# A change to a kernel

A Trainium2 kernel in Tile. Each change is traced through the code before it is run; then its result is given, and at the end why.

## The inputs

From the reference program:

~~~python
D_MODEL = 1024
BATCH = 1
SEQ = 128
DEPTH = 2
DEC_BATCH = 1
DEC_SEQ = 256
PAST_LEN = 128
GRID_W = 64
ROPE_BASE = 10000.0
CONV_W = 512
CONV_K = 31
DIFF_HEADS = 4
DIFF_HD = 64
DIFF_W = DIFF_HEADS * 2 * DIFF_HD
MLA_HEADS = 8
MLA_NOPE = 64
MLA_ROPE = 32
MLA_QK = MLA_NOPE + MLA_ROPE
MLA_V = 64
MLA_Q_RANK = 384
MLA_KV_RANK = 256
MLA_W = MLA_HEADS * MLA_V
N_BRANCH = 3
D_FF = 4 * D_MODEL
IN_COLS = 2 * CONV_W + 3 * DIFF_W + MLA_Q_RANK + MLA_KV_RANK + MLA_ROPE + N_BRANCH * D_MODEL
Q_BLOCK = 128
EPS = 1e-6
kernel_name = 'hybrid_diffusion_conformer_diffattn_mla_step'
_first_inputs = setup_inputs
_narrow_inputs = setup_inputs
~~~

The reference program's inputs, by name, type and shape:

~~~text
x_prompt: float32 [1, 128, 1024]
x_sample: float32 [1, 256, 1024]
cache_diff_k: float32 [1, 2, 128, 4, 128]
cache_diff_v: float32 [1, 2, 128, 4, 128]
cache_mla_ckv: float32 [1, 2, 128, 256]
cache_mla_kpe: float32 [1, 2, 128, 32]
c: float32 [1, 1024]
c_ctx: float32 [1024]
mod_w: float32 [2, 1024, 6144]
mod_b: float32 [2, 6144]
norm1_g: float32 [2, 1024]
w_in: float32 [2, 1024, 6304]
conv_dw: float32 [2, 31, 512]
conv_b: float32 [2, 512]
conv_norm_g: float32 [2, 512]
w_conv_out: float32 [2, 512, 1024]
diff_q_norm: float32 [2, 64]
diff_k_norm: float32 [2, 64]
diff_lambda: float32 [2, 4, 64]
diff_subln: float32 [2, 128]
w_diff_out: float32 [2, 512, 1024]
mla_q_a_norm: float32 [2, 384]
mla_kv_a_norm: float32 [2, 256]
w_uq: float32 [2, 384, 768]
w_ukv: float32 [2, 256, 1024]
mla_q_norm: float32 [2, 96]
mla_k_norm: float32 [2, 96]
w_mla_out: float32 [2, 512, 1024]
w_out: float32 [2, 1024, 1024]
norm2_g: float32 [2, 1024]
w_up: float32 [2, 1024, 4096]
w_down: float32 [2, 4096, 1024]
~~~

## The kernel

This version passes the check below. Parts that the changes do not touch are left out, as marked.

~~~python
import math
from contextlib import ExitStack
import numpy as np
import concourse.bacc as bacc
import concourse.bass as bass
import concourse.tile as tile
from concourse import mybir
from concourse.bass_utils import run_bass_kernel_spmd
from concourse.masks import make_identity
F32 = mybir.dt.float32
F32R = mybir.dt.float32r
I32 = mybir.dt.int32
BF16 = mybir.dt.bfloat16
AF = mybir.ActivationFunctionType
ALU = mybir.AluOpType
AX = mybir.AxisListType
PSUM = bass.MemoryType.PSUM
P = 128
D = 1024
KD = 8
L = 2
NP = 128
NS = 256
T = NP + NS
NT = 3
NK = 512
CB = 4
CK = 31
PAD = 15
UW = PAD + NP + PAD + NS + PAD
ZW = UW - 2 * PAD
ZSEG = ((0, 0, NP), (NP + PAD, NP, NS))
ZTOK = (0, NP + PAD, 2 * NP + PAD)
DH = 4
MH = 8
FB = 32
EPS = 1e-6
GRID_W = 64
SEGS = ((0, NP, 0), (NP, T, 1))
PV = {}
_o = 0
for _n, _w in (("n1", 8), ("n2", 8), ("modb", 48), ("cb", CB), ("cg", CB), ("dw", CB * CK),
               ("qa", 3), ("kva", 2), ("dq", 1), ("sub", 1), ("mq", 1), ("mk", 1)):
    PV[_n] = (_o, _o + _w)
    _o += _w
PVW = _o
ROW = {}
_o = 0
for _n, _w in (("dq", 64), ("dk", 64), ("mqt", 32), ("mkt", 32), ("lam", 256)):
    ROW[_n] = (_o, _o + _w)
    _o += _w
ROWW = _o
RT = {"dc": (0, 64), "dsn": (64, 128), "mc": (128, 160), "msn": (160, 192)}
RTW = 192
AB = 3
MODS = ((0, 1), (2, 5), (3, 4))
def weight_pieces():
    out = []
    def add(key, name, l, nkb, cols, per):
        for i, k0 in enumerate(range(0, nkb, per)):
            out.append(((l, *key, i), name, l, range(k0, min(k0 + per, nkb)), cols))
    def r(a, n):
        return list(range(a, a + n))
    def mod(l, s):
        for p in range(KD):
            add(("mod", s, p), "mod_w", l, KD, r(1024 * MODS[s][0] + P * p, P) + r(1024 * MODS[s][1] + P * p, P), 4)
    mod(0, 0)
    for l in range(L):
        for i in range(1 if l == 0 else AB):
            add(("u", i), "w_in", l, KD, r(512 + P * i, P) + r(P * i, P), 4)
        for c in range(2):
            for i in range(3):
                add(("qkv", i, c), "w_in", l, KD, r(1024 + 512 * i + 256 * c, 256), 4)
        add(("c", 0), "w_in", l, KD, r(2560, 256), 4)
        add(("c", 1), "w_in", l, KD, r(2816, 256), 4)
        add(("c", 2), "w_in", l, KD, r(3072, 160), 4)
        for i in range(1 if l == 0 else AB, 4):
            add(("u", i), "w_in", l, KD, r(512 + P * i, P) + r(P * i, P), 4)
        for g in range(2):
            add(("uq", g), "w_uq", l, 3, r(384 * g, 384), 2)
            add(("ukv", g), "w_ukv", l, 2, r(512 * g, 512), 2)
            for i in range(4):
                add(("g", 1 + g, i), "w_in", l, KD, r(3232 + 1024 * (1 + g) + 256 * i, 256), 4)
            for i in range(4):
                n, w = (("od", "w_diff_out"), ("om", "w_mla_out"))[g]
                add((n, i), w, l, 4, r(256 * i, 256), 4)
        if l == 0:
            mod(0, 2)
            mod(0, 1)
        for i in range(4):
            add(("g", 0, i), "w_in", l, KD, r(3232 + 256 * i, 256), 4)
            add(("oc", i), "w_conv_out", l, 4, r(256 * i, 256), 4)
        for i in range(4):
            add(("wo", i), "w_out", l, KD, r(256 * i, 256), 4)
        for f in range(2):
            for i in range(8):
                add(("up", f, i), "w_up", l, KD, r(2048 * f + 256 * i, 256), 4)
            for i in range(4):
                for j, k0 in enumerate(range(16 * f, 16 * f + 16, 4)):
                    out.append(((l, "dn", f, i, j), "w_down", l, range(k0, k0 + 4), r(256 * i, 256)))
    return out
PIECES = weight_pieces()
WOFF = {}
# ... lines 104 to 107 left out
WLEN = _o
PIECE = 1024
W = {"qT": 12, "kT": 20, "s0": 4, "s": 5, "t": 4, "od": 8, "mq": 10, "mk": 10, "ms": 7.5, "mt": 1.7, "bc": 8}
ENGINES = {mybir.EngineType.PE, mybir.EngineType.Activation, mybir.EngineType.DVE}
SLOT = {"z": 400, "tmp": 400, "tmpA": 400, "x": 388}
AHEAD = 400
SLOTS = {"h": 16, "z": 5, "ot": 3, "o": 12, "cq": 10, "G": 16, "tmp": 3, "tmpA": 2, "e": 3, "eT": 2, "x": 16}
PBANKS = {"mm": 3, "sc": 2, "tw": 1, "ta": 1, "av": 1}
TE = T + 2
class Body:
    def __init__(self, ctx, tc, t):
        self.tc, self.nc, self.t = tc, tc.nc, t
        self.V, self.A, self.E = self.nc.vector, self.nc.scalar, self.nc.tensor
        self.ctx = ctx
        self.n = 0
        self.todo, self.flags, self.pre = [], set(), {}
        self.cp = ctx.enter_context(tc.tile_pool(name="cp", bufs=1))
        self.wp = ctx.enter_context(tc.tile_pool(name="wp", bufs=1))
        self.hp = ctx.enter_context(tc.tile_pool(name="hp", bufs=1))
        self.dp = ctx.enter_context(tc.tile_pool(name="dp", bufs=1, space=bass.MemoryType.DRAM))
        self.ps = ctx.enter_context(tc.tile_pool(name="ps", bufs=1, space=PSUM))
    def nm(self, s):
        self.n += 1
        return f"{s}_{self.n}"
    def tl(self, pool, shape, tag, bufs=1, dt=F32):
        return pool.tile(shape, dt, tag=tag, name=self.nm(tag), bufs=bufs)
    def slot(self, tag, w=T, dt=F32):
        t = (self.xp if tag == "x" else self.hp).tile([P, SLOT.get(tag, T)], dt, tag=tag, name=self.nm(tag), bufs=SLOTS[tag])
        return t[:, :w]
    def psum(self, tag):
        return self.ps.tile([P, 512], F32, tag=tag, name=self.nm(tag),
                            bufs=PBANKS[tag])
    def raw(self, key, pool=None):
        off, nk, nc_ = WOFF[key]
        w = self.tl(pool or self.wp, [P, PIECE], "wr", 8 if pool else 4)
        with self.tc.high_priority(AHEAD):
            self.nc.sync.dma_start(
                out=w[:, : nk * nc_],
                in_=self.t["wts"][off : off + P * nk * nc_].rearrange("(p n) -> p n", p=P),
            )
        return w, nk, nc_
    def piece(self, key):
        if key in self.pre:
            return self.pre.pop(key)
        return self.split(self.raw(key))
    def split(self, raw):
        w, nk, nc_ = raw
        n = nk * nc_
        hi = self.tl(self.wp, [P, PIECE], "wh", 4, F32R)
        lo = self.tl(self.wp, [P, PIECE], "wl", 3, F32R)
        with self.tc.high_priority(AHEAD):
            self.A.copy(hi[:, :n], w[:, :n])
            self.V.tensor_tensor(lo[:, :n], w[:, :n], hi[:, :n].bitcast(F32), ALU.subtract)
        return (hi[:, :n].rearrange("p (k c) -> p k c", k=nk),
                lo[:, :n].rearrange("p (k c) -> p k c", k=nk))
    def passes(self, ps, ah, al, bh, bl, start, stop):
        self.E.matmul(ps, ah, bh, start=start, stop=False)
        self.E.matmul(ps, ah, bl, start=False, stop=False)
        self.E.matmul(ps, al, bh, start=False, stop=stop)
    def fm(self, pss, keys, act, n=T, cols=((0, P), (P, 2 * P)), first=True, last=True, k_outer=False):
        k0, nk = 0, len(act)
        for key in keys:
# ... lines 170 to 174 left out
            for j, k in jk:
                c = slice(*cols[j])
                ah, al = act[k0 + k]
                self.passes(pss[j][: cols[j][1] - cols[j][0], :n], hi[:, k, c], lo[:, k, c], ah, al,
                            first and k0 + k == 0, last and k0 + k == nk - 1)
                yield 1
            k0 += kn
    def tm(self, pss, n, keys, acts):
        k0, nk = 0, len(acts[0])
        for key in keys:
            hi, lo = self.piece(key)
            kn = hi.shape[1]
            for ps, act in zip(pss, acts):
                for k in range(kn):
                    ah, al = act[k0 + k]
                    self.passes(ps[:, :n], ah, al, hi[:, k, :], lo[:, k, :], k0 + k == 0, k0 + k == nk - 1)
                    yield n / T
            k0 += kn
    def after(self, n, f):
        self.todo.append([n, f])
    def tick(self, w):
        for e in self.todo:
            e[0] -= w
        while self.todo and self.todo[0][0] <= 0:
            self.todo.pop(0)[1]()
    def weave(self, main, *sides):
        st = [[g, 0, None] for g in sides]
        def step(e):
            if e[2] and e[2] not in self.flags:
                return False
            d = next(e[0], StopIteration)
            if d is StopIteration:
                st.remove(e)
            else:
                e[2] = d if isinstance(d, str) else None
                e[1] = 0 if e[2] else e[1] + d
            return True
        for w in main:
            if isinstance(w, str):
                while w not in self.flags:
                    assert any([step(e) for e in list(st)]), (w, [e[2] for e in st])
                continue
            self.tick(w)
            for e in list(st):
                e[1] -= w
                while e in st and e[1] <= 0 and step(e):
                    pass
                e[1] = max(e[1], 0) if e[2] else e[1]
        while st:
            assert any([step(e) for e in list(st)]), [e[2] for e in st]
        self.tick(1 << 20)
    @staticmethod
    def finish(g):
        try:
            while True:
                next(g)
        except StopIteration as e:
            return e.value
    @staticmethod
    def tok(act, tt):
        s = slice(tt * P, tt * P + P)
        return [(h[:, s], l[:, s]) for h, l in act]
    def rsqrt(self, v, n):
        V = self.V
        h = self.tl(self.hp, [P, 48], "nwh", 2, I32)[:, :n]
        y = self.tl(self.hp, [P, 48], "nwy", 4)[:, :n]
        a = self.tl(self.hp, [P, 48], "nwa", 2)[:, :n]
        V.tensor_scalar(h, v.bitcast(I32), 1, None, op0=ALU.logical_shift_right)
        V.tensor_scalar(y.bitcast(I32), h, -1, 0x5F3759DF, op0=ALU.mult, op1=ALU.add)
        for _ in range(3):
            V.tensor_tensor(a, y, y, ALU.mult)
            V.scalar_tensor_tensor(a, a, -0.5, v, ALU.mult, ALU.mult)
            V.scalar_tensor_tensor(y, a, 1.5, y, ALU.add, ALU.mult)
        return y
    def rstd_bc(self, acc, toks):
        V = self.V
        st = self.psum("tw")
        for i, o in enumerate(toks):
            self.E.matmul(st[:, i : i + 1], acc[:, o : o + P], self.ones[:, :1], start=True, stop=True)
        v = self.tl(self.hp, [P, 4], "nwv", 2)
        V.tensor_scalar(v[:, :NT], st[:, :NT], EPS, None, op0=ALU.add)
        y = self.rsqrt(v[:, :NT], NT)
        dg = self.slot("tmp")
        for i in range(NT):
            V.tensor_scalar(dg[:, i * P : (i + 1) * P], self.ident, y[:, i : i + 1], None, op0=ALU.mult)
        yield W["bc"]
        bc = self.psum("tw")
        self.E.matmul(bc[:, :T], self.ones, dg, start=True, stop=True)
        yield 1
        return bc
    def square_acc(self, acc, src, scale, first, w=T, tag="tmp"):
        if first:
            self.A.activation(acc[:, :w], src, AF.Square, scale=scale)
        else:
            s = self.slot(tag, ZW)
            self.A.activation(s[:, :w], src, AF.Square, scale=scale)
            self.V.tensor_tensor(acc[:, :w], acc[:, :w], s[:, :w], ALU.add)
    def hl(self, tag="h", w=T):
        return self.slot(tag, w, F32R), self.slot(tag, w, F32R)
    def mod_unit(self, l, s, p, pool=None):
        V, E = self.V, self.E
        ps = self.psum("mm")
        for h in range(2):
            w, _, n = self.raw((l, "mod", s, p, h), pool)
            for j in range(4):
                E.matmul(ps[32 * j : 32 * j + 32, :256], self.cond[:, 4 * h + j, :], w[:, j * 256 : j * 256 + 256],
                         start=h == 0, stop=h == 1, tile_position=(0, 32 * j))
        m = self.tl(pool, [P, 256], "m", 5) if pool else self.slot("tmpA", 256)
        self.A.copy(m, ps[:, :256])
        def rest():
            pt = self.psum("tw")
            for i in range(2):
                E.matmul(pt[:, 2 * i : 2 * i + 2], m[:, i * P : i * P + P], self.sel, start=True, stop=True)
            for i in range(2):
                b = 8 * MODS[s][i] + p
                V.tensor_scalar(self.modT[l][:, b, :], pt[:, 2 * i : 2 * i + 2],
                                self.pv[l][:, PV["modb"][0] + b : PV["modb"][0] + b + 1], None, op0=ALU.add)
        if pool:
            return rest
        self.after(4, rest)
    def mod_block(self, l, b):
        V = self.V
        w = self.tl(self.xp, [P, D], "wm", 2)
        with self.tc.high_priority(AHEAD):
            self.nc.sync.dma_start(out=w, in_=self.t["modwT"][l - 1, b * P : b * P + P, :])
        for c in range(2):
            j = self.tl(self.xp, [P, D], "wj", 1, BF16)
            V.scalar_tensor_tensor(j, w, 1.0, self.srow[:, c, :], ALU.mult, ALU.mult,
                                   accum_out=self.modT[l][:, b, c : c + 1])
        V.tensor_scalar(self.modT[l][:, b, :], self.modT[l][:, b, :],
                        self.pv[l][:, PV["modb"][0] + b : PV["modb"][0] + b + 1], None, op0=ALU.add)
    def scale_vec(self, l, blk, gname):
        a = self.tl(self.cp, [P, KD, 2], "scv", 2)
        g = self.pv[l][:, PV[gname][0] : PV[gname][1]]
        self.V.scalar_tensor_tensor(a, self.modT[l][:, blk : blk + KD, :], 1.0,
                                    g.unsqueeze(2).to_broadcast([P, KD, 2]), ALU.add, ALU.mult)
        return a
    def norm_consts(self, l, gname, sh, sc):
        self.na = self.scale_vec(l, sc, gname)
        self.nb = self.modT[l][:, sh : sh + KD, :]
    def ahead(self, b):
        V, A = self.V, self.A
        t = self.slot("tmp", TE)
        for s, e, c in SEGS:
            V.tensor_scalar(t[:, s:e], self.x[b][:, s:e], self.na[:, b, c : c + 1], None, op0=ALU.mult)
        V.tensor_copy(t[:, T:TE], self.nb[:, b, :])
        hi, lo = self.hl("x", TE)
        A.copy(hi, t)
        V.tensor_tensor(lo, t, hi.bitcast(F32), ALU.subtract)
        return hi, lo
    def norm_block(self, b, bc):
        g = self.norm_steps(b, bc)
        next(g)
        return next(g)
    def norm_steps(self, b, bc):
        hi, lo = self.hl()
        t = self.slot("tmpA")
        for s, e, c in SEGS:
            self.V.scalar_tensor_tensor(t[:, s:e], self.x[b][:, s:e], self.na[:, b, c : c + 1],
                                        bc[:, s:e], ALU.mult, ALU.mult)
            self.A.activation(hi[:, s:e], t[:, s:e], AF.Identity, bias=self.nb[:, b, c : c + 1], scale=1.0)
        yield
        for s, e, c in SEGS:
            self.V.scalar_tensor_tensor(lo[:, s:e], t[:, s:e], self.nb[:, b, c : c + 1], hi[:, s:e].bitcast(F32),
                                        ALU.add, ALU.subtract)
        yield hi, lo
    def rstd_sb(self, ahead=AHEAD):
        r = self.slot("G")
        with self.tc.high_priority(ahead):
            bc = self.finish(self.rstd_bc(self.acc, (0, P, 2 * P)))
            self.A.copy(r, bc[:, :T])
        return r
    def g_tile(self):
        return self.slot("G")
    def residual(self, l, ps, b, gate, ahead, sq):
        x = self.x[b]
        for s, e, c in SEGS:
            self.V.scalar_tensor_tensor(x[:, s:e], ps[:, s:e], self.modT[l][:, gate + b, c : c + 1],
                                        x[:, s:e], ALU.mult, ALU.add)
        if ahead:
            self.ah.append(self.ahead(b))
        if sq:
            if b == 0:
                self.acc = self.slot("z", ZW)
            self.square_acc(self.acc, x, 1.0 / 32.0, b == 0)
    def setup(self):
        nc, t, V = self.nc, self.t, self.V
        sp = ExitStack()
        self.sp = sp.enter_context(self.tc.tile_pool(name="sp", bufs=1))
        self.sp_close = sp.close
        craw = self.tl(self.cp, [P, KD, 2], "craw")
        self.cond = self.tl(self.cp, [P, KD, 32], "cond")
        th = self.tl(self.cp, [P, KD, 2], "cth")
        with self.tc.high_priority(1 << 16):
            nc.scalar.dma_start(out=craw, in_=t["cond"])
            V.memset(self.cond, 0.0)
            self.A.activation(th, craw, AF.Tanh, scale=0.5)
            V.tensor_scalar(th, th, 0.5, 0.5, op0=ALU.mult, op1=ALU.add)
            V.tensor_tensor(self.cond[:, :, 0:2], th, craw, ALU.mult)
        self.pv, self.modT = [], []
        for l in range(L):
            pv = self.tl(self.cp, [P, PVW], f"pv{l}")
            nc.gpsimd.dma_start(out=pv, in_=t["pv"][l])
            self.pv.append(pv)
            self.modT.append(self.tl(self.cp, [P, 48, 2], f"modT{l}"))
        self.x = [self.slot("G") for _ in range(KD)]
        self.xd = self.dp.tile([P, KD, T], F32, name="xd")
        self.ident = self.tl(self.cp, [P, P], "ident")
        make_identity(nc, self.ident)
        self.sel = self.tl(self.cp, [P, 2], "sel")
        V.tensor_reduce(self.sel, self.ident.rearrange("p (j c) -> p c j", j=4)[:, 0:2, :], AX.X, ALU.add)
        self.ones = self.tl(self.cp, [P, P], "ones")
        V.memset(self.ones, 1.0)
        self.rt = self.tl(self.cp, [P, 2, RTW], "rt")
        nc.gpsimd.dma_start(out=self.rt, in_=t["rope"])
        self.u = self.tl(self.cp, [P, CB, UW], "u")
        V.memset(self.u, 0.0)
    def cond_rows(self):
        self.srow = self.tl(self.xp, [P, 2, D], "srow")
        self.nc.gpsimd.dma_start(out=self.srow, in_=self.t["condrow"].partition_broadcast(P))
        for c in range(2):
            for i in range(0, D, 256):
                th = self.slot("tmp", 256)
                v = self.srow[:, c, i : i + 256]
                self.A.activation(th, v, AF.Tanh, scale=0.5)
                self.V.tensor_scalar(th, th, 0.5, 0.5, op0=ALU.mult, op1=ALU.add)
                self.V.tensor_tensor(v, th, v, ALU.mult)
    def layer_consts(self, l):
        V, nc = self.V, self.nc
        row = self.tl(self.cp, [P, ROWW], "row")
        nc.gpsimd.dma_start(out=row, in_=self.t["row"][l].partition_broadcast(P))
        self.rowt = row
        def r(n):
            return row[:, ROW[n][0] : ROW[n][1]]
        def fold(cn, sn, gain, w):
            c = self.rt[:, :, RT[cn][0] : RT[cn][1]]
            s = self.rt[:, :, RT[sn][0] : RT[sn][1]]
            cg = self.tl(self.cp, [P, 2, w], "cg" + gain)
            sg = self.tl(self.cp, [P, 2, w], "sg" + gain)
            g = r(gain)
            V.tensor_tensor(cg, c, g.unsqueeze(1).to_broadcast([P, 2, w]), ALU.mult)
            q = w // 4
            g4 = g.rearrange("p (a h j) -> p a h j", a=2, h=2)
# ... lines 418 to 426 left out
        lp = r("lam").rearrange("p (f d) -> p f d", f=4)
        pr = self.tl(self.cp, [P, 2, 64], "lpr")
        V.tensor_tensor(pr, lp[:, 0:4:2, :], lp[:, 1:4:2, :], ALU.mult)
        s = self.tl(self.cp, [P, 2], "lsum")
        V.tensor_reduce(s, pr, AX.X, ALU.add)
        self.A.activation(s, s, AF.Exp)
        li = 0.8 - 0.6 * math.exp(-0.3 * l)
        self.neglam = self.tl(self.cp, [P, 1], "neglam")
        V.tensor_tensor(self.neglam, s[:, 1:2], s[:, 0:1], ALU.subtract)
        V.tensor_scalar(self.neglam, self.neglam, -li, None, op0=ALU.add)
        self.sub = self.tl(self.cp, [P, 1], "sub")
        a, b = PV["sub"]
        V.tensor_scalar(self.sub, self.pv[l][:, a:b], 1.0 - li, None, op0=ALU.mult)
        self.dw = self.tl(self.cp, [P, CB * CK], "dwh")
        a, b = PV["dw"]
        V.tensor_scalar(self.dw, self.pv[l][:, a:b], 0.5, None, op0=ALU.mult)
        self.cgh = self.tl(self.cp, [P, CB], "cgh")
        a, b = PV["cg"]
        V.tensor_scalar(self.cgh, self.pv[l][:, a:b], 0.5, None, op0=ALU.mult)
    def rope(self, x, tab, n, w):
        V = self.V
        cg, sg = tab
        q = w // 4
        def half(a, k):
            return a.rearrange("p n (a h j) -> p n a h j", a=2, h=2)[:, :, :, k, :]
        for i in range(2):
            tm = self.slot("tmp", n * w).rearrange("p (n w) -> p n w", n=n)
            for h in range(2):
                V.tensor_tensor(half(tm, h), half(x[:, i], 1 - h),
                                sg[:, i, :].rearrange("p (a h j) -> p a h j", a=2, h=2)[:, :, h, :]
                                .unsqueeze(1).to_broadcast([P, n, 2, q]), ALU.mult)
            V.tensor_tensor(x[:, i], x[:, i], cg[:, i, :].unsqueeze(1).to_broadcast([P, n, w]), ALU.mult)
            V.tensor_tensor(x[:, i], x[:, i], tm, ALU.add)
    def sumsq(self, dst, src, scale, n, d, tag="tmp"):
        s = self.slot(tag, ZW)[:, : n * d].rearrange("p (n d) -> p n d", d=d)
        self.A.activation(s, src, AF.Square, scale=scale)
        self.V.tensor_reduce(dst, s, AX.X, ALU.add)
    def qkv(self, l, h, c):
        V, A, t = self.V, self.A, self.t
        d = self.d[c]
        v = self.tl(self.ap, [P, 4, 256], "v", 3)
        cs = slice(256 * c, 256 * c + 256)
        self.nc.gpsimd.dma_start(out=v[:, 3, :], in_=t["cv"][l][:, cs])
        d["v"] = v
        for i in range(3):
# ... lines 472 to 494 left out
            else:
                xf = xs.rearrange("p t (n d) -> p (t n) d", d=64)
                V.tensor_tensor(xf, xf, y.unsqueeze(2).to_broadcast([P, NT * 4, 64]), ALU.mult)
                dk = self.rowt[:, ROW["dk"][0] : ROW["dk"][1]]
                V.tensor_tensor(x4[:, 0], x4[:, 0], dk.unsqueeze(1).to_broadcast([P, 4, 64]), ALU.mult)
                self.nc.scalar.dma_start(out=t["nk"][l][:, cs], in_=xs[:, 0, :])
                self.rope(x4[:, 1:3], self.tab["dk"], 4, 64)
            d["qk"[i]] = xs
            self.flags.add(f"{'qk'[i]}{c}")
    def qkv_T(self, l, c):
        A, E = self.A, self.E
        d = self.d[c]
        for i in range(2):
# ... lines 508 to 515 left out
            for hh in range(2):
                pt = self.psum("tw")
                for j in range(NT):
                    E.transpose(pt[:, j * P : j * P + P], xs[:, j, hh * P : hh * P + P], self.ident)
                if i == 0:
                    a, b = PV["dq"]
                    A.activation(dst[:, hh, 0:P], pt[:, 0:P], AF.Identity, scale=self.pv[l][:, a:b])
                    A.copy(dst[:, hh, P:T], pt[:, P:T])
                else:
                    A.copy(dst[:, hh, 0:T], pt[:, :T])
                yield 2
        self.flags.add(f"kT{c}")
    def cproj(self, l, h):
        V, A = self.V, self.A
# ... lines 530 to 532 left out
        for i in range(3):
# ... lines 534 to 536 left out
            for j, ps in enumerate(pss):
                b = 2 * i + j
                if b < 3:
                    hi = self.slot("cq", T, F32R)
                    lo = self.slot("cq", T, F32R)
                    g = self.pv[l][:, PV["qa"][0] + b : PV["qa"][0] + b + 1]
                    A.activation(hi, ps[:, :T], AF.Identity, scale=g)
                    V.scalar_tensor_tensor(lo, ps[:, :T], g, hi.bitcast(F32), ALU.mult, ALU.subtract)
# ... lines 545 to 555 left out
    def cproj_norms(self, l):
        V, A, E, t = self.V, self.A, self.E, self.t
# ... lines 558 to 560 left out
        for i in range(NT):
            E.matmul(st[:, i : i + 1], self.accq[:, i * P : i * P + P], self.ones[:, :1], start=True, stop=True)
        self.cqe = self.tl(self.ap, [P, NT], "cqe", 1)
        V.tensor_scalar(self.cqe, st[:, :NT], EPS, EPS, op0=ALU.add, op1=ALU.mult)
# ... lines 565 to 567 left out
        cc = self.slot("tmp", 256).rearrange("p (b t) -> p b t", b=2)
        self.nc.sync.dma_start(out=cc, in_=t["cckvT"][l])
        ch = self.tl(self.ap, [P, 2, P], "cch", 1, F32R)
        cl = self.tl(self.ap, [P, 2, P], "ccl", 1, F32R)
# ... lines 572 to 575 left out
        for b in range(2):
            x = self.hold[b]
            g = self.pv[l][:, PV["kva"][0] + b : PV["kva"][0] + b + 1]
            V.scalar_tensor_tensor(x, x, g, bc[:, :T], ALU.mult, ALU.mult)
            self.nc.scalar.dma_start(out=t["nckv"][l][:, b, :], in_=x[:, 0:P])
# ... lines 581 to 585 left out
        yield 4
        pt = self.psum("tw")
        for i in range(NT):
            E.transpose(pt[:, i * P : i * P + 96], self.kx[0:96, i * P : i * P + P], self.ident[0:96, 0:96])
        kss = self.tl(self.ap, [P, 4], "kss", 1)
        pe = self.tl(self.ap, [P, 4, 32], "pe", 1)
        self.nc.sync.dma_start(out=pe[:, 3, :], in_=t["cpe"][l])
        V.tensor_copy(pe[:, 0:3, :], pt[:, :T].rearrange("p (t d) -> p t d", t=NT)[:, :, 64:96])
        self.nc.scalar.dma_start(out=t["npe"][l], in_=pe[:, 0, :])
        sq = self.slot("tmp", P).rearrange("p (t d) -> p t d", t=4)
        V.tensor_tensor(sq, pe, pe, ALU.mult)
        V.tensor_reduce(kss, sq, AX.X, ALU.add)
        V.tensor_scalar(kss, kss, 1.0 / 96.0, EPS, op0=ALU.mult, op1=ALU.add)
        mkt = self.rowt[:, ROW["mkt"][0] : ROW["mkt"][1]]
# ... lines 600 to 602 left out
        V.tensor_copy(pg[:, 1:3, :], pe[:, 1:3, :])
        self.rope(pg[:, 1:3, :].unsqueeze(2), self.tab["mkt"], 1, 32)
        self.kpe, self.kss = pg, kss
        self.flags.add("ckv")
    def softmax2(self, q, k, tt, k0, n, scale, s1):
        V, A, E = self.V, self.A, self.E
        nm = self.tl(self.ap, [P, 2], "nm", 4)
        qs = slice(tt * P, tt * P + P)
        ks = slice(k0, k0 + n)
        if n <= 256 and q[0].shape[0] > 64:
            sc = self.psum("sc")
            parts = [sc[:, c * n : c * n + n] for c in range(2)]
            for c in range(2):
                E.matmul(parts[c], q[c][:, qs], k[c][:, ks], start=True, stop=True)
            V.tensor_reduce(nm, sc[:, : 2 * n].rearrange("p (c k) -> p c k", c=2), AX.X, ALU.max, negate=True)
        else:
            parts = []
            for c in range(2):
                sc = self.psum("sc")
                E.matmul(sc[:, :n], q[c][:, qs], k[c][:, ks], start=True, stop=True)
                V.tensor_reduce(nm[:, c : c + 1], sc[:, :n], AX.X, ALU.max, negate=True)
                parts.append(sc[:, :n])
        V.tensor_tensor(nm, nm, scale, ALU.mult)
# ... lines 626 to 632 left out
    def weightsT(self, e, n):
        pt = self.psum("ta")
        for j in range(0, n, P):
            self.E.transpose(pt[:, j : j + P], e[:, j : j + P], self.ident)
        eT = self.slot("eT")
        self.A.copy(eT[:, :n], pt[:, :n])
        return eT
    def to_fm(self, o, gain):
        V, A, E = self.V, self.A, self.E
        pt = self.psum("ta")
        for tt in range(NT):
            E.transpose(pt[:, tt * P : tt * P + P], o[:, tt, :], self.ident)
        hi = self.slot("o", T, F32R)
        lo = self.slot("o", T, F32R)
        if gain is None:
            A.copy(hi, pt[:, :T])
            V.tensor_tensor(lo, pt[:, :T], hi.bitcast(F32), ALU.subtract)
        else:
            A.activation(hi, pt[:, :T], AF.Identity, scale=gain)
            V.scalar_tensor_tensor(lo, pt[:, :T], gain, hi.bitcast(F32), ALU.mult, ALU.subtract)
        return hi, lo
    def diff_attention(self, c):
        V, A, E = self.V, self.A, self.E
# ... lines 656 to 658 left out
        o = [self.slot("ot").rearrange("p (t e) -> p t e", t=NT) for _ in range(2)]
        units = [(tt, hd) for tt in range(NT) for hd in range(2)]
        st, av = {}, None
        def scores(tt, hd):
# ... lines 663 to 705 left out
    def mla_q(self, l, g):
        V, A = self.V, self.A
# ... lines 708 to 728 left out
    def mla_kv(self, l, g):
        V, A = self.V, self.A
# ... lines 731 to 734 left out
        for pr in range(2):
# ... lines 736 to 753 left out
            k8 = kr.rearrange("p i n d -> p (i n) d")
            V.tensor_tensor(k8[:, :, 0:64], k8[:, :, 0:64], y.unsqueeze(2).to_broadcast([P, 8, 64]), ALU.mult)
            V.tensor_tensor(kr[:, :, :, 64:96], self.kpe[:, 2 * pr : 2 * pr + 2, :].unsqueeze(2).to_broadcast([P, 2, 4, 32]),
                            y.rearrange("p (i n) -> p i n", i=2).unsqueeze(3).to_broadcast([P, 2, 4, 32]), ALU.mult)
            ks.append(kr)
        self.m[g].update(ks=ks, vm=vm)
        self.flags.add(f"mk{g}")
    def mla_T(self, l, g):
        A, E = self.A, self.E
# ... lines 763 to 768 left out
        for hh in range(4):
            pt = self.psum("tw")
            for tt in range(NT):
                E.transpose(pt[0:96, tt * P : tt * P + P], m["x4"][:, tt, hh, :], self.ident)
            A.activation(qs[hh // 2][0:96, hh % 2, :], pt[0:96, :T], AF.Identity,
                         scale=self.pv[l][0:96, PV["mq"][0] : PV["mq"][1]])
            if hh < 3:
                yield 2
# ... lines 777 to 780 left out
        for pr in range(2):
            kT = self.tl(self.ap, [P, 2, NK], "kT", 3)
            for i in range(2):
                hh = 2 * pr + i
                pt = self.psum("tw")
                for tt in range(4):
                    E.transpose(pt[0:96, tt * P : tt * P + P], m["ks"][tt // 2][:, tt % 2, hh, :], self.ident)
                A.activation(kT[0:96, i, :], pt[0:96, :], AF.Identity,
                             scale=self.pv[l][0:96, PV["mk"][0] : PV["mk"][1]])
                yield 2
            m["pairs"].append((qs[pr], kT))
        self.flags.add(f"mkT{g}")
    def mla_attention(self, g):
        V, A, E = self.V, self.A, self.E
        yield f"mkT{g}"
        pairs, vm, qsc = (self.m[g][n] for n in ("pairs", "vm", "qsc"))
        for pr, (qT, kT) in enumerate(pairs):
            o = self.slot("ot").rearrange("p (t e) -> p t e", t=NT)
            for tt in range(NT):
# ... lines 800 to 816 left out
                V.tensor_tensor(o[:, tt, :].rearrange("p (h e) -> p h e", h=2),
                                av[:, :P].rearrange("p (h e) -> p h e", h=2),
                                r.unsqueeze(2).to_broadcast([P, 2, 64]), ALU.mult)
            yield 2
            if g == 1:
# ... lines 822 to 826 left out
    def conv_in(self, l, b, act, rstd=None):
        V, A = self.V, self.A
# ... lines 829 to 835 left out
        else:
            bias = self.tl(self.cp, [P, 4], "ubias")
            V.tensor_scalar(bias[:, 0:2], pg[:, T:TE], 0.5, None, op0=ALU.mult)
            V.tensor_tensor(th, pg[:, :T], rstd, ALU.mult)
# ... lines 840 to 852 left out
    def conv(self, l):
        z = [self.slot("z", ZW) for _ in range(CB)]
        cb = PV["cb"][0]
        acc = self.slot("z", ZW)
        for b in range(CB):
            self.V.tensor_scalar(z[b], self.u[:, b, 0:ZW], self.dw[:, b * CK : b * CK + 1],
                                 self.pv[l][:, cb + b : cb + b + 1], op0=ALU.mult, op1=ALU.add)
            for k in range(1, CK):
                self.V.scalar_tensor_tensor(z[b], self.u[:, b, k : k + ZW],
                                            self.dw[:, b * CK + k : b * CK + k + 1], z[b], ALU.mult, ALU.add)
            self.square_acc(acc, z[b], 512 ** -0.5, b == 0, ZW, "tmpA")
        self.z, self.zacc = z, acc
    def conv_norm(self):
        V, A = self.V, self.A
# ... lines 867 to 883 left out
    def gate(self, l, br, i, h):
        out = []
        pss = [self.psum("mm") for _ in range(2)]
        yield from self.fm(pss, [(l, "g", br, i, 0), (l, "g", br, i, 1)], h)
        for ps in pss:
            g = self.g_tile()
            self.A.activation(g, ps[:, :T], AF.Tanh, scale=0.5)
            out.append(g)
        return out
    def branch_out(self, l, key, i, o, gate, m):
        V = self.V
        tag = "sc" if key == "oc" else "mm"
        pss = [self.psum(tag) for _ in range(2)]
        yield from self.fm(pss, [(l, key, i, 0)], o)
        for j, ps in enumerate(pss):
            g = gate[j]
            V.scalar_tensor_tensor(g, g, 1.0, ps[:, :T], ALU.add, ALU.mult)
            if m is not None:
                V.tensor_tensor(m[2 * i + j], m[2 * i + j], g, ALU.add)
    def first_norm(self):
        V, m = self.V, self.modT[0]
        na = self.na = self.tl(self.cp, [P, KD, 2], "na0")
        self.nb = m[:, 0:KD, :]
        h, rests, steps = [None] * KD, [], {}
        def rest(b):
            rests[b]()
            g = PV["n1"][0] + b
            V.tensor_scalar(na[:, b, :], m[:, 8 + b, :], 1.0, self.pv[0][:, g : g + 1], op0=ALU.add, op1=ALU.mult)
        def norm(*bs):
            for b in bs:
                if b >= 0:
                    steps[b] = self.norm_steps(b, r)
                    next(steps[b])
                else:
                    h[~b] = next(steps[~b])
        def conv(n):
            for _ in range(n):
                next(cv)
        cv = self.conv_in(0, 0, h)
        with self.tc.manual_schedule(engines=ENGINES):
            for b in range(KD):
                if b == 2:
                    self.acc = self.slot("z", ZW)
                    for k in range(KD):
                        with self.tc.high_priority(AHEAD):
                            self.nc.sync.dma_start(out=self.x[k], in_=self.t["xT"][:, k, :])
                        self.square_acc(self.acc, self.x[k], 1.0 / 32.0, k == 0)
                if b == 5:
# ... lines 932 to 956 left out
    def mixers(self, l):
# ... lines 958 to 967 left out
        self.ap = ap.enter_context(self.tc.tile_pool(name=f"ap{l}", bufs=1))
# ... lines 969 to 975 left out
        self.xp = self.xs.enter_context(self.tc.tile_pool(name=f"xp{l}", bufs=1))
        if l + 1 < L:
            self.cond_rows()
        self.norm_consts(l, "n2", 24, 32)
        self.x, out, self.ah = [], [], []
        for i in range(4):
            gc = yield from self.gate(l, 0, i, h)
            yield from self.branch_out(l, "oc", i, self.oc, gc, m)
            for b in (2 * i, 2 * i + 1):
                hi, lo = self.hl()
                self.A.activation(hi, m[b], AF.Copy, scale=0.5)
                self.V.scalar_tensor_tensor(lo, m[b], 0.5, hi.bitcast(F32), ALU.mult, ALU.subtract)
                out.append((hi, lo))
                x = self.slot("G")
                self.nc.gpsimd.dma_start(out=x, in_=self.t["xT"][:, b, :] if l == 0 else self.xd[:, b, :])
                self.x.append(x)
        for i in range(4):
            pss = [self.psum("sc" if i % 2 else "mm") for _ in range(2)]
            yield from self.fm(pss, [(l, "wo", i, 0), (l, "wo", i, 1)], out)
            for j, ps in enumerate(pss):
                self.residual(l, ps, 2 * i + j, 16, True, True)
    def dense(self, l, h, m):
        units = [(s, p) for s in (2, 1) for p in range(KD)] if l == 0 else []
        def unit(n):
            for _ in range(n):
                if units:
                    self.mod_unit(0, *units.pop(0))
                    yield 4
        yield from self.qkv(l, h, 0)
        yield from self.qkv(l, h, 1)
        yield from self.cproj(l, h)
        todo = list(range(1 if l == 0 else AB, CB))
        yield from self.conv_in(l, todo.pop(0), h)
        yield from unit(1)
        yield from self.mla_q(l, 0)
        for b in todo:
            yield from self.conv_in(l, b, h)
            yield from unit(1)
        if l == 0:
            yield from self.mla_kv(l, 0)
        for i in range(4):
            m += yield from self.gate(l, 1, i, h)
            yield from unit(1)
            if l > 0 and i == 0:
                yield from self.mla_kv(l, 0)
            if i == (1 if l == 0 else 2):
                yield from self.mla_q(l, 1)
            if i == (2 if l == 0 else 3):
                yield from self.mla_kv(l, 1)
        yield "od1"
        for i in range(4):
            yield from self.branch_out(l, "od", i, self.od, m[2 * i : 2 * i + 2], None)
            yield from unit(1)
        self.flags.add("od")
        gm = []
        for i in range(4):
            gm += yield from self.gate(l, 2, i, h)
            yield from unit(1)
        yield "om1"
        self.conv(l)
        for i in range(4):
            yield from self.branch_out(l, "om", i, self.om, gm[2 * i : 2 * i + 2], m)
            if i == 0:
                self.flags.add("z")
            yield from unit(1)
        yield from unit(len(units))
        yield "oc"
    def chains(self, l):
        for c in range(2):
            yield from self.qkv_T(l, c)
        yield from self.cproj_norms(l)
        for g in range(2):
            yield from self.mla_T(l, g)
        yield from self.conv_norm()
    def attention(self):
        for c in range(2):
            yield from self.diff_attention(c)
        for g in range(2):
            yield from self.mla_attention(g)
    def mlp(self, l):
        V, A = self.V, self.A
        rstd = self.rstd_sb()
        act = self.ah
        last = l + 1 == L
        todo = [] if last else [*range(16), *range(24, 40), *range(16, 24), *range(40, 48)]
        def mod(n):
            for _ in range(n):
                if todo:
                    self.mod_block(l + 1, todo.pop(0))
        for f in range(2):
            fs = []
            for i in range(8):
                pss = [self.psum("sc" if i % 2 else "mm") for _ in range(2)]
                yield from self.fm(pss, [(l, "up", f, i, 0), (l, "up", f, i, 1)], act, TE)
                for ps in pss:
                    r = self.slot("tmp", TE)
                    V.tensor_copy(r[:, T:TE], ps[:, T:TE])
                    V.tensor_tensor(r[:, :T], ps[:, :T], rstd, ALU.mult)
                    for s, e, c in SEGS:
                        A.activation(r[:, s:e], r[:, s:e], AF.Relu, bias=r[:, T + c : T + c + 1])
                    A.activation(r[:, :T], r[:, :T], AF.Square)
                    hi, lo = self.slot("h", T, F32R), self.slot("o" if len(fs) < 12 else "cq", T, F32R)
                    A.copy(hi, r[:, :T])
                    V.tensor_tensor(lo, r[:, :T], hi.bitcast(F32), ALU.subtract)
                    fs.append((hi, lo))
                mod(1)
            if f == 1 and not last:
                self.norm_consts(l + 1, "n1", 0, 8)
                self.ah = []
            for i in range(4):
                pp = [self.psum("mm" if i % 2 == 0 else "sc") for _ in range(2)]
                yield from self.fm(pp, [(l, "dn", f, i, j) for j in range(4)], fs)
                for j in range(2):
                    b = 2 * i + j
                    with self.tc.high_priority(2000):
                        self.residual(l, pp[j], b, 40, *[f == 1 and not last] * 2)
                    if f == 1:
                        dst = self.t["yT"] if last else self.xd
                        self.nc.scalar.dma_start(out=dst[:, b, :], in_=self.x[b])
                    mod(2)
    def run(self):
        self.setup()
        for l in range(L):
            if l > 0:
                self.layer_consts(l)
            self.finish(self.mixers(l))
            self.finish(self.mlp(l))
        self.xs.close()
def blocks(a, n):
    return np.ascontiguousarray(np.moveaxis(a.reshape(*a.shape[:-1], n, P), -1, 0))
def rope_tables():
    out = np.zeros((P, 2, RTW), np.float32)
    tok = np.arange(NS)
    pos = np.stack([tok // GRID_W, tok % GRID_W], 1).astype(np.float32)
    for w, cn, sn in ((64, "dc", "dsn"), (32, "mc", "msn")):
        half = w // 2
        inv = np.float32(10000.0) ** (-np.arange(0, half, 2, dtype=np.float32) / np.float32(half))
        ang = pos[:, :, None] * inv
        c, s = np.cos(ang), np.sin(ang)
        cc = np.stack([c, c], 2).reshape(NS, w)
        ss = np.stack([-s, s], 2).reshape(NS, w)
        for n, v in ((cn, cc), (sn, ss)):
            out[:, :, RT[n][0] : RT[n][1]] = v.reshape(2, P, w).transpose(1, 0, 2)
    return out
def arrays(i):
    f = {k: np.asarray(v) for k, v in i.items()}
    a = {}
    wts = np.empty(WLEN, np.float32)
    for key, name, l, kb, cols in PIECES:
        off, nk, nc_ = WOFF[key]
        w = f[name][l][kb[0] * P : (kb[-1] + 1) * P, :]
        c = np.asarray(cols)
        cuts = np.split(c, np.where(np.diff(c) != 1)[0] + 1)
        w = np.concatenate([w[:, q[0] : q[-1] + 1] for q in cuts], 1)
        wts[off : off + P * nk * nc_] = w.reshape(nk, P, nc_).transpose(1, 0, 2).reshape(-1)
    a["wts"] = wts
    x = np.concatenate([f["x_prompt"][0], f["x_sample"][0]], 0)
    a["xT"] = np.ascontiguousarray(x.reshape(T, KD, P).transpose(2, 1, 0))
    cond = np.stack([f["c_ctx"], f["c"][0]], 0)
    a["condrow"] = np.ascontiguousarray(cond)
    a["modwT"] = np.ascontiguousarray(f["mod_w"][1:].transpose(0, 2, 1))
    a["cond"] = np.ascontiguousarray(cond.reshape(2, KD, P).transpose(2, 1, 0))
    pv = np.ones((L, P, PVW), np.float32)
    row = np.empty((L, ROWW), np.float32)
    for l in range(L):
        def put(n, v):
            pv[l, : v.shape[0], PV[n][0] : PV[n][1]] = v
        put("n1", blocks(f["norm1_g"][l], KD))
        put("n2", blocks(f["norm2_g"][l], KD))
        put("modb", blocks(f["mod_b"][l], 48))
        put("cb", blocks(f["conv_b"][l], CB))
        put("cg", blocks(f["conv_norm_g"][l], CB))
        put("dw", f["conv_dw"][l].reshape(CK, CB, P).transpose(2, 1, 0).reshape(P, CB * CK))
        put("qa", blocks(f["mla_q_a_norm"][l], 3))
        put("kva", blocks(f["mla_kv_a_norm"][l], 2))
        put("dq", np.concatenate([f["diff_q_norm"][l]] * 2)[:, None])
        put("sub", f["diff_subln"][l][:, None])
        put("mq", f["mla_q_norm"][l][:64, None])
        put("mk", f["mla_k_norm"][l][:64, None])
        for n, v in (("dq", f["diff_q_norm"][l]), ("dk", f["diff_k_norm"][l]),
                     ("mqt", f["mla_q_norm"][l][64:]), ("mkt", f["mla_k_norm"][l][64:]),
                     ("lam", f["diff_lambda"][l].reshape(-1))):
            row[l, ROW[n][0] : ROW[n][1]] = v
    a["pv"], a["row"] = pv, row
    a["rope"] = rope_tables()
    a["ckT"] = np.ascontiguousarray(f["cache_diff_k"][0].transpose(0, 3, 2, 1))
    a["cv"] = np.ascontiguousarray(f["cache_diff_v"][0].reshape(L, P, 512))
    a["cckvT"] = np.ascontiguousarray(f["cache_mla_ckv"][0].reshape(L, P, 2, P).transpose(0, 3, 2, 1))
    a["cpe"] = np.ascontiguousarray(f["cache_mla_kpe"][0])
    return a
OUTS = {"yT": (P, KD, T), "nk": (L, P, 512), "nv": (L, P, 512), "nckv": (L, P, 2, P), "npe": (L, P, 32)}
def kernel(**inputs):
    nc = bacc.Bacc("TRN2", target_bir_lowering=False, num_devices=1, dynamic_dma_scratch_size=2048)
    arr = arrays(inputs)
    t = {n: nc.dram_tensor(n, a.shape, mybir.dt.from_np(a.dtype), kind="ExternalInput").ap() for n, a in arr.items()}
    for n, s in OUTS.items():
        t[n] = nc.dram_tensor(n, s, F32, kind="ExternalOutput").ap()
# ... lines 1173 to 1175 left out
    y = r["yT"].transpose(2, 1, 0).reshape(T, D)
    return (np.ascontiguousarray(y[None, :NP]), np.ascontiguousarray(y[None, NP:]),
            r["nk"].reshape(1, L, P, DH, P), r["nv"].reshape(1, L, P, DH, P),
            r["nckv"].transpose(0, 3, 2, 1).reshape(1, L, P, 256), r["npe"].reshape(1, L, P, 32))
~~~

## The check

Each version is built for the chip and then run in the instruction-level simulator with its race detector on. The run must end, and the outputs must be finite and agree with the reference within bounds. A version can fail by a data race, a semaphore race, a deadlock, NaN or inf, wrong values, a read of memory that it has not written, or a refusal by the build. The simulator fills memory that was never written with NaN and refuses most reads of bytes that still belong to an earlier tile. Tile gives a tile its slot at its first write; tiles of one tag take their slots in the order in which the code first writes them, while other ready work may be reordered; a deadlock over slots is found when the kernel is built.

## Change 1, to the kernel above

~~~diff
--- before.py
+++ after.py
@@ -53,7 +53,7 @@
 RT = {"dc": (0, 64), "dsn": (64, 128), "mc": (128, 160), "msn": (160, 192)}
 RTW = 192
 AB = 3
-MODS = ((0, 1), (2, 5), (3, 4))
+MODS = ((0, 1, 8, 8), (2, 2, 1, 4), (3, 1, 8, 8))
 def weight_pieces():
     out = []
     def add(key, name, l, nkb, cols, per):
@@ -62,8 +62,9 @@
     def r(a, n):
         return list(range(a, a + n))
     def mod(l, s):
-        for p in range(KD):
-            add(("mod", s, p), "mod_w", l, KD, r(1024 * MODS[s][0] + P * p, P) + r(1024 * MODS[s][1] + P * p, P), 4)
+        for p in range(MODS[s][3]):
+            a = MODS[s][0] * D + MODS[s][1] * p * P
+            add(("mod", s, p), "mod_w", l, KD, r(a, P) + r(a + MODS[s][2] * P, P), 4)
     mod(0, 0)
     for l in range(L):
         for i in range(1 if l == 0 else AB):
@@ -271,6 +272,10 @@
             self.V.tensor_tensor(acc[:, :w], acc[:, :w], s[:, :w], ALU.add)
     def hl(self, tag="h", w=T):
         return self.slot(tag, w, F32R), self.slot(tag, w, F32R)
+    @staticmethod
+    def mod_cols(s, p):
+        a, d = MODS[s][0] * KD + MODS[s][1] * p, MODS[s][2]
+        return slice(a, a + d + 1, d)
     def mod_unit(self, l, s, p, pool=None):
         V, E = self.V, self.E
         ps = self.psum("mm")
@@ -284,11 +289,13 @@
         def rest():
             pt = self.psum("tw")
             for i in range(2):
-                E.matmul(pt[:, 2 * i : 2 * i + 2], m[:, i * P : i * P + P], self.sel, start=True, stop=True)
-            for i in range(2):
-                b = 8 * MODS[s][i] + p
-                V.tensor_scalar(self.modT[l][:, b, :], pt[:, 2 * i : 2 * i + 2],
-                                self.pv[l][:, PV["modb"][0] + b : PV["modb"][0] + b + 1], None, op0=ALU.add)
+                E.transpose(pt[:, i * P : i * P + P], m[:, i * P : i * P + P], self.ident)
+            t = self.tl(self.cp, [P, 2, 2], "modt", 2)
+            V.tensor_reduce(t, pt[:, : 2 * P].rearrange("p (i j c) -> p i c j", i=2, j=4)[:, :, 0:2, :], AX.X, ALU.add)
+            b = self.mod_cols(s, p)
+            o = PV["modb"][0]
+            V.tensor_tensor(self.modT[l][:, b, :], t, self.pv[l][:, o + b.start : o + b.stop : b.step]
+                            .unsqueeze(2).to_broadcast([P, 2, 2]), ALU.add)
         if pool:
             return rest
         self.after(4, rest)
@@ -296,7 +303,7 @@
         V = self.V
         w = self.tl(self.xp, [P, D], "wm", 2)
         with self.tc.high_priority(AHEAD):
-            self.nc.sync.dma_start(out=w, in_=self.t["modwT"][l - 1, b * P : b * P + P, :])
+            self.nc.sync.dma_start(out=w, in_=self.t["modwT"][l, b * P : b * P + P, :])
         for c in range(2):
             j = self.tl(self.xp, [P, D], "wj", 1, BF16)
             V.scalar_tensor_tensor(j, w, 1.0, self.srow[:, c, :], ALU.mult, ALU.mult,
@@ -381,8 +388,6 @@
         self.xd = self.dp.tile([P, KD, T], F32, name="xd")
         self.ident = self.tl(self.cp, [P, P], "ident")
         make_identity(nc, self.ident)
-        self.sel = self.tl(self.cp, [P, 2], "sel")
-        V.tensor_reduce(self.sel, self.ident.rearrange("p (j c) -> p c j", j=4)[:, 0:2, :], AX.X, ALU.add)
         self.ones = self.tl(self.cp, [P, P], "ones")
         V.memset(self.ones, 1.0)
         self.rt = self.tl(self.cp, [P, 2, RTW], "rt")
@@ -995,7 +1000,7 @@
             for j, ps in enumerate(pss):
                 self.residual(l, ps, 2 * i + j, 16, True, True)
     def dense(self, l, h, m):
-        units = [(s, p) for s in (2, 1) for p in range(KD)] if l == 0 else []
+        units = [(s, p) for s in (2, 1) for p in range(MODS[s][3])] if l == 0 else []
         def unit(n):
             for _ in range(n):
                 if units:
@@ -1057,11 +1062,12 @@
         rstd = self.rstd_sb()
         act = self.ah
         last = l + 1 == L
-        todo = [] if last else [*range(16), *range(24, 40), *range(16, 24), *range(40, 48)]
+        todo = [] if last else [(l, b) for b in range(40, 48)] + [
+            (l + 1, b) for b in (*range(16), *range(24, 40), *range(16, 24), *range(40, 48))]
         def mod(n):
             for _ in range(n):
                 if todo:
-                    self.mod_block(l + 1, todo.pop(0))
+                    self.mod_block(*todo.pop(0))
         for f in range(2):
             fs = []
             for i in range(8):
@@ -1092,7 +1098,7 @@
                     if f == 1:
                         dst = self.t["yT"] if last else self.xd
                         self.nc.scalar.dma_start(out=dst[:, b, :], in_=self.x[b])
-                    mod(2)
+                    mod(3 - f)
     def run(self):
         self.setup()
         for l in range(L):
@@ -1133,7 +1139,7 @@
     a["xT"] = np.ascontiguousarray(x.reshape(T, KD, P).transpose(2, 1, 0))
     cond = np.stack([f["c_ctx"], f["c"][0]], 0)
     a["condrow"] = np.ascontiguousarray(cond)
-    a["modwT"] = np.ascontiguousarray(f["mod_w"][1:].transpose(0, 2, 1))
+    a["modwT"] = np.ascontiguousarray(f["mod_w"].transpose(0, 2, 1))
     a["cond"] = np.ascontiguousarray(cond.reshape(2, KD, P).transpose(2, 1, 0))
     pv = np.ones((L, P, PVW), np.float32)
     row = np.empty((L, ROWW), np.float32)
~~~

### Trace

1. Hunks in order.
 - `MODS` becomes (base block, step per p, distance, count) per stage.
 - `mod(l, s)` in `weight_pieces` takes its columns from it. This touches `PIECES` and the DRAM array `wts`.
 - New `mod_cols(s, p)` returns a strided slice over the 48 modulation blocks.
 - `rest()` in `mod_unit`: two matmuls against `sel` become two PE transposes into the `tw` bank, one VectorE reduce into a new tile `modt` (pool `cp`, 2 slots), and one VectorE add into `modT`.
 - `mod_block`: DRAM index `l - 1` becomes `l`.
 - `setup`: `sel` and its reduce are removed.
 - `dense`: the unit list has `MODS[s][3]` entries per stage.
 - `mlp`: `todo` holds (layer, block) pairs with eight layer-0 blocks in front, and `mod(2)` becomes `mod(3 - f)`.
 - `arrays`: `modwT` holds both layers.

2. Block coverage. `a = MODS[s][0] * KD + MODS[s][1] * p`.
 - Stage 0: p=0 gives 0 and 8, p=3 gives 3 and 11, p=7 gives 7 and 15. That covers 0..15.
 - Stage 1: p=0 gives 16,17; p=1 gives 18,19; p=3 gives 22,23. That covers 16..23 with four units.
 - Stage 2: p=0 gives 24,32; p=7 gives 31,39. That covers 24..39.
 Blocks 40..47 of layer 0 are no longer made by any unit, so they must come from `mlp`.

3. Do the weight columns match? Stage 0, p=3: a = 384, second run 384+1024 = 1408, which are blocks 3 and 11. Stage 1, p=1: a = 2048+256 = 2304, block 18, second run 2432, block 19. Stage 2, p=7: a = 3072+896 = 3968, block 31, second run 4992, block 39. For stage 1 the two runs join; `np.diff(c) != 1` finds no cut, and one slice of 256 columns results. Each piece is still 4 k-blocks by 256 columns = 1024 elements per partition, equal to `PIECE`. `self.raw((l, "mod", s, p, h), pool)` asks for stage 1 only with p below 4, as listed. The printed code that builds `WOFF` is partly left out (lines 104 to 107); its keys come from `PIECES`.

4. Slice lengths. For d=8 the slice is a:a+9:8, nine positions, two elements; for d=1 it is a:a+2:1, two elements. Can a step that does not divide the length be indexed? `lp[:, 1:4:2, :]` has length 3 and step 2 and is multiplied with a two-element partner in the passing kernel, so the count rounds up. Largest stops: 40 in `modT` (48 blocks), and in `pv` o + 40 with o = 16, inside `modb` at 16..64.

5. The arithmetic in `rest`. `ps[32 * j : 32 * j + 32, :256]` holds, at row 32j+r, the partial sum of k-blocks j and 4+j for cond column r; all 128 rows are written because `self.cond` is 32 wide and zero beyond column 1. The copy `m` is therefore complete. The transpose puts m[32j+r, 128i+c] at pt[c, 128i+32j+r]. The view `"p (i j c) -> p i c j", i=2, j=4` gives c=32; `[:, :, 0:2, :]` is [P,2,2,4] with steps 128, 1, 32. Reducing the last axis sums over j and gives t[c, i, r]. The old form summed the same four values through `sel`. The target `modT[l][:, b, :]` is [P,2,2] with i selecting the block, and the bias [P,2] is broadcast over r. Index order agrees.

6. Legality. The transposes are fp32 in, fp32 out, with `self.ident`, as in `to_fm`. They fill 256 fp32 of one 512-fp32 bank. Both may clear written-bits over the bank; the Trainium skill's PSUM page says such a clear changes only bits, not data, and nothing accumulates here. VectorE reads PSUM as its only input in the reduce and writes an SBUF fp32 tile; the add has three SBUF operands, all starting at partition 0. The read covers only columns 0..255, all written.

7. Removed `sel`: who else names it? The printed users were its construction and the removed matmul. Left-out parts of `first_norm` cannot be inspected; nothing printed requires it there. `ident` is written in `setup` before any unit, and `sel` itself was built from it, so the dependence on `make_identity` existed before. Space: `sel` goes (8 bytes before padding), `modt` comes as two slots of 16 bytes before padding; the growth is tens of bytes per partition.

8. Slots in `rest`. `pt` is first written by the transposes and last read by the reduce two lines later; `modt` is written by the reduce and read by the next instruction. Within `manual_schedule` the order PE, PE, DVE, DVE runs forward: the transpose waits for `m`, the reduce for both transposes. Can the single `tw` bank close a cycle? The tile's life starts and ends inside one `rest` call, as the old one did, and no consumer of another `tw` tile was added inside. The part of `first_norm` that calls the `rests` is left out; `rest(b)` there reads `m[:, 8 + b, :]`, which unit p=b wrote just before.

9. Unit supply in `dense`, layer 0. There are 8 + 4 = 12 units. Calls: 1 after the first `conv_in`, 2 for todo [2, 3], 4 in gate 1, 4 in the od loop: 11. The twelfth runs at i=0 of gate 2. Later `unit(1)` yields nothing and `unit(len(units))` is `unit(0)`. The first eight are stage 2, read by `norm_consts(l, "n2", 24, 32)`; the last four are stage 1, read by `residual(..., 16, ...)`. Both reads follow `dense`. Does the shorter list disturb the weave? Sides lose 16 units of pacing weight, but string waits (`while w not in self.flags`) drive them regardless, and `tmpA` is held by fewer units, none near `self.conv(l)`.

10. Who writes layer-0 blocks 40..47 before `residual(l, pp[j], b, 40, ...)`? In f=0 the up loop calls `mod(1)` eight times: i=0 pops (0,40), i=4 pops (0,44), i=7 pops (0,47). The first residual is emitted after that, so all eight writes precede the reads in the code. The residual carries `high_priority(2000)` while the block's VectorE work does not; does priority overtake data? The dependence is a recorded RAW on `modT`, so it only waits. No cycle: `mod_block` needs `wm`, `wj` and `srow`, none of which waits for the down-projection bank.

11. Operands of `mod_block` at l=0. `modwT` is now (2, 6144, 1024), and `self.t["modwT"][l, ...]` gives layer 0 with l=0 and layer 1 with l=1. `self.srow` is built in `mixers` when `l + 1 < L`, true for l=0, from the same cond in `condrow`. `self.xp` is that layer's pool, still used by `ahead`. `self.pv[0]` supplies the bias.

12. Count of calls. `todo` has 8 + 48 = 56 entries. f=0: 8 + 4·2·3 = 32. f=1: 8 + 4·2·2 = 24. Sum 56, so nothing is left over. After f=0, layer 1 has 24 blocks: 0..15 and 24..31. `norm_consts(l + 1, "n1", 0, 8)` at f=1 reads 0..15, already written. The remaining 24 (32..39, 16..23, 40..47) finish before layer 1's later reads. For the last layer `todo` is empty, as before.

13. Numerics. The layer-0 gate now comes from fp32 multiply and accumulate on VectorE instead of fp32 PE partial sums; layer 1 already takes that path. The bf16 tile `j` is only the discarded product, while `accum_out` goes to the fp32 `modT`.

14. Weighing. Every block has exactly one producer before its first reader, the counts close at 12 and 56, and the new operands are legal. The riskiest new access is the read of `modT[0]` blocks 40..47 in the f=0 residuals, closed by the eight `mod(1)` calls over the head of `todo`. Residual doubt rests on left-out `first_norm` lines and on slot timing in the weave. The forecast is a pass.

Verdict before the run: it passes the check (chance of passing: 88 in 100).

### Result

The version passed the check.

## Why change 1 passed

A near version read memory that it had not written, or went out of bounds:

~~~text
RuntimeError: Attempt to read data for sbuf tensor modT1_7_85 (id: 12) accessed memory that's uninitialized
~~~

From that version to this one:

~~~diff
--- before.py
+++ after.py
@@ -1099,5 +1099,5 @@
                         dst = self.t["yT"] if last else self.xd
                         self.nc.scalar.dma_start(out=dst[:, b, :], in_=self.x[b])
-                    mod(2)
+                    mod(3 - f)
     def run(self):
         self.setup()
~~~

The easiest place to break is the supply of modulation blocks in `mlp(0)`. The change puts eight layer-0 blocks, 40..47, in front of the 48 layer-1 blocks, so `todo` holds 56 entries, and only calls to `mod` take them out. With `mod(3 - f)` the pops are 8 + 4·2·3 = 32 for f=0 and 8 + 4·2·2 = 24 for f=1, together 56.

The near version keeps `mod(2)`: 8 + 16 = 24 per half, 48 in all. Eight entries stay in the list. These are its tail, layer-1 blocks 40..47, because the list ends with `*range(40, 48)`. For the last layer `todo` is `[]`, so nothing makes them later. Layer 1's `self.residual(l, pp[j], b, 40, ...)` then reads `self.modT[l][:, gate + b, c : c + 1]`. The message names `modT1` as uninitialized and gives no column or instruction, so that this is the faulting read is likely.

The rule that decides the case comes from the code's counts and from the simulator's refusal of unwritten bytes. The other reader at risk, the f=0 residual on layer-0 blocks 40..47, is kept right by the eight `mod(1)` calls before it, in both versions.

The trace in hindsight. The forecast was right. Step 12 decided it: 56 entries, 32 + 24 pops, nothing left over, layer-1 blocks 40..47 last. Step 10 closed the layer-0 reader with eight pops before the first residual. Step 14 named that reader as the riskiest access; the near run failed on `modT1`, the tail that step 12 had closed. Part of step 8 rested on the left-out loop of `first_norm`, and step 9's remark on the weave's pacing was argued without a schedule. The pass settles both for the build and the simulator, and with them step 7's question whether a left-out line still uses `sel`. Chip behaviour: not run.

To carry over. When a change lengthens a work list that is drained by a fixed number of calls, sum the pops over all loops against the new length, and find who reads what the last entries write.
